# A change to a kernel

A Trainium2 kernel in Tile. Each change is traced through the code before it is run; then its result is given, and at the end why.

## The inputs

From the reference program:

~~~python
D_MODEL = 1024
BATCH = 1
SEQ = 1024
DEPTH = 1
ROPE_THETA = 10000.0
RMS_EPS = 1e-6
NEG_INF = -1e30
MLA_HEADS = 8
MLA_Q_RANK = 256
MLA_KV_RANK = 128
MLA_NOPE_DIM = 64
MLA_ROPE_DIM = 32
MLA_V_DIM = 64
MLA_QK_DIM = MLA_NOPE_DIM + MLA_ROPE_DIM
MLA_WIDTH = MLA_HEADS * MLA_V_DIM
Q_BLOCK = 128
DIL_CONFIGS = ((128, 1), (512, 4), (2048, 16))
DIL_GROUPS = len(DIL_CONFIGS)
DIL_HEADS_PER_GROUP = 8
DIL_HEAD_DIM = 64
DIL_HEADS = DIL_GROUPS * DIL_HEADS_PER_GROUP
DIL_QKV_WIDTH = DIL_HEADS * DIL_HEAD_DIM
DIL_WIDTH = DIL_HEADS_PER_GROUP * DIL_HEAD_DIM
IN_SPLITS = (MLA_Q_RANK, MLA_KV_RANK, MLA_ROPE_DIM, MLA_WIDTH,
             DIL_QKV_WIDTH, DIL_QKV_WIDTH, DIL_QKV_WIDTH, DIL_WIDTH,
             D_MODEL, D_MODEL)
IN_WIDTH = sum(IN_SPLITS)
kernel_name = "hybrid_mla_dilated_gated_encoder"
_drawn_inputs = setup_inputs
def setup_inputs(seed: int = 0) -> dict:
    key = jax.random.key(seed)
    ks = jax.random.split(key, 14)
    f32 = jnp.float32
    def normal(k, shape, fan_in):
        return jax.random.normal(k, shape, f32) * fan_in ** -0.5
    def gain(k, shape):
        return 1.0 + 0.02 * jax.random.normal(k, shape, f32)
    x = jax.random.normal(ks[0], (BATCH, SEQ, D_MODEL), f32)
    positions = jnp.broadcast_to(jnp.arange(SEQ, dtype=jnp.int32)[None, :], (BATCH, SEQ))
    return {
        "x": x,
        "positions": positions,
        "attn_norm_g": gain(ks[1], (DEPTH, D_MODEL)),
        "w_in": normal(ks[2], (DEPTH, D_MODEL, IN_WIDTH), D_MODEL),
        "b_gate": 0.02 * jax.random.normal(ks[3], (DEPTH, 2 * D_MODEL), f32),
        "mla_q_norm_g": gain(ks[4], (DEPTH, MLA_Q_RANK)),
        "mla_kv_norm_g": gain(ks[5], (DEPTH, MLA_KV_RANK)),
        "w_uq": normal(ks[6], (DEPTH, MLA_Q_RANK, MLA_HEADS * MLA_QK_DIM), MLA_Q_RANK),
        "w_ukv": normal(ks[7], (DEPTH, MLA_KV_RANK, MLA_HEADS * (MLA_NOPE_DIM + MLA_V_DIM)), MLA_KV_RANK),
        "w_o_mla": normal(ks[8], (DEPTH, MLA_WIDTH, D_MODEL), MLA_WIDTH),
        "w_o_dil": normal(ks[9], (DEPTH, DIL_WIDTH, D_MODEL), DIL_WIDTH),
        "w_out": normal(ks[10], (DEPTH, D_MODEL, D_MODEL), D_MODEL),
        "final_norm_g": gain(ks[11], (D_MODEL,)),
    }
def setup_inputs(seed=0):
    import zlib
    import numpy as np
    out = dict(_drawn_inputs(seed))
    spreads = {}
    factors = {'attn_norm_g': 8.0,
     'b_gate': 21.74,
     'mla_q_norm_g': 8.0,
     'mla_kv_norm_g': 8.0,
     'final_norm_g': 8.012}
    for name, (base, spread) in spreads.items():
        noise = np.random.default_rng([zlib.crc32(name.encode()), seed]).standard_normal(out[name].shape)
        drawn = base * np.exp(spread * noise) if base else spread * noise
        out[name] = __import__('jax').numpy.asarray(drawn.astype(out[name].dtype))
    for name, factor in factors.items():
        out[name] = (out[name] * factor).astype(out[name].dtype)
    return out
~~~

## The kernel

This version passes the check below. Parts that the changes do not touch are left out, as marked.

~~~python
from contextlib import ExitStack
import numpy as np
import concourse.bacc as bacc
import concourse.bass as bass
import concourse.tile as tile
from concourse import mybir
from concourse.bass_utils import run_bass_kernel_spmd
F32 = mybir.dt.float32
F32R = mybir.dt.float32r
I32 = mybir.dt.int32
AF = mybir.ActivationFunctionType
ALU = mybir.AluOpType
AX = mybir.AxisListType
PSUM = bass.MemoryType.PSUM
DRAM = bass.MemoryType.DRAM
S = 1024
D = 1024
EPS = 1e-6
NEG = -8e30
MAGIC = 12582912.0
INV_2PI = 0.15915493667125702
C_2PI = (6.28125, 0.0019350051879882812, 3.019915981956753e-07, 2.5579538487363607e-12)
# ... lines 23 to 33 stand in the diff
ZG = (4, 5, 6, 7, 0, 1, 2, 3, *range(16, 24), *range(8, 16))
def run_all(gen):
    while True:
        try:
            next(gen)
        except StopIteration as e:
            return e.value
class Net:
# ... lines 42 to 44 left out
    def feed(self, n):
        self.owed += n
        while self.owed >= 1:
            self.owed -= 1
            if self.manual:
                next(self.fill, None)
                continue
            with self.tc.issue_after(self.anchor.ins):
                next(self.fill, None)
    def dma(self, out, in_):
        out, in_ = (x.bitcast(F32) if x.dtype == F32R else x for x in (out, in_))
        self.nc.sync.dma_start(out=out, in_=in_)
# ... lines 57 to 61 left out
    def split(self, raw, h, l, sub):
        self.nc.scalar.copy(out=h, in_=raw)
        sub.tensor_tensor(out=l, in0=raw, in1=h.bitcast(F32), op=ALU.subtract)
# ... lines 65 to 68 left out
    def wtile(self, src, wp=None, n=8, bufs=4, raw=None):
# ... lines 70 to 74 left out
        for k in range(0, n, 4):
# ... lines 76 to 78 left out
            self.split(raw[:, k:k + m], h[:, :m], l[:, :m], self.nc.gpsimd)
            w.append((h, l))
        return w
    def at(self, w, i):
        return tuple(x[:, i % 4] for x in w[i // 4])
    def proj_steps(self, w, half, pool):
        ps = pool.tile([128, 512], F32, name="pj")
        t = slice(half * 512, half * 512 + 512)
        for kc in range(8):
            self.mm3(ps, *self.at(w, kc), self.hTh[:, kc, t], self.hTl[:, kc, t], kc == 0, kc == 7)
            if kc < 7:
                yield
# ... lines 91 to 98 left out
        self.ident, self.ga, self.gq, self.hb, self.iv = c[:, 0:128], c[:, 128:136], c[:, 136:139], c[:, 139:155], c[:64, 155:156]
# ... lines 100 to 106 left out
        for _ in range(3):
# ... lines 108 to 127 left out
    def latent_proj(self, lp, wl, xp, pj):
# ... lines 129 to 135 left out
        for half in range(2):
            ps = [pj.tile([128, 512], F32, name="pj") for _ in range(4)]
# ... lines 138 to 148 left out
            for kc, t in todo:
                ts = slice(512 * half + 128 * t, 512 * half + 128 * t + 128)
# ... lines 151 to 160 left out
    def token_factors(self, xp, pp):
# ... lines 162 to 169 left out
        pt = pp.tile([128, 512], F32, name="pj")
# ... lines 171 to 222 left out
    def latents(self, up, lp, tp, pj):
# ... lines 224 to 226 left out
        for half in range(2):
# ... lines 228 to 242 left out
            for i in range(4):
                w = 128 if i < 3 else 64
                pt = pj.tile([128, 512], F32, name="pj")
# ... lines 246 to 265 left out
                ps = pj.tile([128, 512], F32, name="pj")
# ... lines 267 to 281 left out
                ps = pj.tile([128, 512], F32, name="pj")
# ... lines 283 to 288 left out
                ps = pj.tile([128, 512], F32, name="pj")
# ... lines 290 to 309 left out
            ps = pj.tile([128, 512], F32, name="pj")[:, :256]
# ... lines 311 to 335 left out
        for kc in range(4):
# ... lines 337 to 374 left out
        for kc in range(4):
            self.mm3(out, w[0][:, kc], w[1][:, kc], act[0][:, kc], act[1][:, kc], k < 4 and kc == 0, k in (1, 4, 5, 6) and kc == 3, skip=True)
    def block_steps(self, n, item, ps, tp):
# ... lines 378 to 381 left out
        def copied(i, x):
            tmp[i] = tp.tile([128, 512], F32, name="st_c", bufs=2)
            act.copy(out=tmp[i], in_=x)
# ... lines 385 to 387 left out
        add = lambda x, i: v.tensor_tensor(out=x, in0=x, in1=tmp[i], op=ALU.add)
# ... lines 389 to 397 left out
        _, g, quad, which = item
# ... lines 399 to 401 left out
        st = {}
# ... lines 403 to 408 left out
        def rope(half, pa, pb):
# ... lines 410 to 412 left out
            def sines():
                for i, x in enumerate((pb, pa)):
                    m.append(tp.tile([128, 512], F32, name=f"rope_m{i}"))
# ... lines 416 to 436 left out
        def low(half, o):
            if g < 2:
                for i in range(2):
                    x, y = views(half, i, o[i])
                    v.tensor_tensor(out=y[1], in0=x, in1=y[0].bitcast(F32), op=ALU.subtract)
# ... lines 442 to 458 left out
        put(11, lambda: low(0, (b, c)))
        put(12, lambda: high(1, (d, a)))
        put(12, lambda: store(0))
        put(12, lambda: low(1, (d, a)))
        put(13, lambda: store(1))
        return steps
    def blocks(self, items, tp, pp):
# ... lines 466 to 469 left out
        steps, ps = {}, {}
# ... lines 471 to 476 left out
        with self.tc.manual_schedule():
            for x in range(1, places + 14):
                n, k = divmod(x - 1, 7)
                j = x - 1
                if j < places:
                    if k == 0:
                        ps[n] = {c: pp.tile([128, 512], F32, name=f"st_{c}{n % 2}") for c in "abcd"}
# ... lines 484 to 499 left out
    def piece(self, src, j, half, zj, br, x, z):
# ... lines 501 to 504 left out
        self.split(x, br[0][:, j, c], br[1][:, j, c], self.nc.gpsimd)
    def fillers(self):
        nc, tc, a = self.nc, self.tc, self.a
        todo = [(j, half) for j in range(4) for half in range(2)]
        with tc.tile_pool(name="zt", reuse_waits="tile", bufs=2, side="right") as tp:
            z_tile = lambda: tp.tile([128, 512], F32, name="zg_z")
            t_tile = lambda: tp.tile([128, 512], F32, name="zg_t")
            tiles = ZG
            src = lambda n: a["wt"][T_ZM + tiles[n]]
            raw, ahead = self.raw, self.ahead
# ... lines 515 to 529 stand in the diff
                for half in range(2):
                    ps = self.pj.tile([128, 512], F32, name="pj")
                    t = slice(half * 512, half * 512 + 512)
                    for kc in range(8):
                        self.mm3(ps, *self.at(w, kc), self.hTh[:, kc, t], self.hTl[:, kc, t], kc == 0, kc == 7)
                        if half == 0 and kc == 0 and n + 2 < len(tiles):
# ... lines 536 to 551 stand in the diff
                    yield
            while todo:
                while not self.dil_done:
                    yield
# ... lines 556 to 558 left out
        right = lambda name, stack, bufs=1: stack.enter_context(tc.tile_pool(name=name, reuse_waits="tile", bufs=bufs, side="right"))
# ... lines 560 to 567 left out
        for dt in range(8):
            if dt % 2 == 0:
                w = self.wtile(a["wod"][dt // 2])
            for half in range(2):
                c = slice(512 * half, 512 * half + 512)
                t, ps = yield from self.o_proj(1, dt, half, w, dt % 2 * 4, range(4), self.brd, t_tile(), self.pj)
                m1[dt, half] = self.m1_pool.tile([128, 512], F32, name=f"m1_{dt}{half}")
                nc.vector.scalar_tensor_tensor(out=m1[dt, half], in0=t, scalar=1.0, in1=ps, op0=ALU.add, op1=ALU.mult)
# ... lines 576 to 578 left out
                yield
        while todo:
            while todo[0][0] >= self.mla_done:
                yield
            j, h2 = todo.pop(0)
            self.piece(self.ma, j, h2, j, self.brm, x_tile(), t_tile())
        for dt in range(8):
            if dt % 2 == 0:
                w = self.wtile(a["wom"][dt // 2], n=6)
            for half in range(2):
                c = slice(512 * half, 512 * half + 512)
                t, ps = yield from self.o_proj(0, dt, half, w, dt % 2 * 3, range(3), self.brm, t_tile(), self.pj)
                nc.vector.scalar_tensor_tensor(out=t, in0=t, scalar=1.0, in1=ps, op0=ALU.add, op1=ALU.mult)
                nc.gpsimd.tensor_tensor(out=m1[dt, half], in0=t, in1=m1[dt, half], op=ALU.add)
                self.early.append((half, dt))
                yield
                if self.stop:
                    return
    def o_proj(self, i, dt, half, w, w0, js, br, t, pp, w3=None):
        c = slice(512 * half, 512 * half + 512)
        ps = pp.tile([128, 512], F32, name="pj")
        self.dma(t, self.gt[8 * i + dt][:, c])
        for j in js:
            wh, wl = self.at(w3, dt) if j == 3 and w3 else self.at(w, w0 + j)
            self.mm3(ps, wh, wl, br[0][:, j, c], br[1][:, j, c], j == js[0], j == js[-1])
            if j < js[-1]:
                yield
        return t, ps
    def mla_attention(self, ap, pp):
        nc = self.nc
        v = nc.vector
        for pair in range(4):
            num = [self.bp.tile([128, 512], F32, name=f"num{i}") for i in range(2)]
            nm = ap.tile([128, 2, 8], F32, name="m_nm", bufs=2)
            den = ap.tile([128, 2, 8], F32, name="m_den", bufs=2)
            for hh in range(2):
                h = pair * 2 + hh
# ... lines 616 to 620 left out
                    self.dma(q[64 + 16 * c:80 + 16 * c], self.qr[c][16 * h:16 * h + 16])
                self.dma(k[0:64], self.kn[64 * h:64 * h + 64])
                self.dma(k[64:96], self.kp)
                self.dma(vv, self.mv.rearrange("(c p) x -> p c x", p=128)[:, :, 128 * h:128 * h + 128])
                for u in range(4):
                    if u % 2 == 0:
                        av = pp.tile([128, 512], F32, name="av", bufs=NB_AV)
                    P = []
                    for b2 in range(2):
                        qb = u * 2 + b2
                        qs = slice(128 * qb, 128 * qb + 128)
                        s = self.sp2.tile([128, S], F32, name="s_mla")
                        for kb in range(2):
                            ks = slice(512 * kb, 512 * kb + 512)
                            self.anchor = self.mm3(s[:, ks], q[:, 0, qs], q[:, 1, qs], k[:, 0, ks], k[:, 1, ks], True, True)
                        v.tensor_reduce(out=nm[:, hh, qb:qb + 1], in_=s, axis=AX.X, op=ALU.max, negate=True)
                        self.feed(FEED[0])
                        p = self.p_first.pop() if self.p_first else self.bp.tile([128, S], F32, name="p", bufs=3)
                        nc.scalar.activation(out=p, in_=s, func=AF.Exp, bias=nm[:, hh, qb:qb + 1], accum_out=den[:, hh, qb:qb + 1])
                        P.append(p)
                    if hh and u % 2:
                        r = self.mla_factors(pair, u // 2, den, ap, pp)
                    a_out = av[:, 256 * (u % 2):256 * (u % 2) + 256]
                    for cp in range(4):
                        pt = pp.tile([128, 512], F32, name="pt", bufs=NB_PT)
                        for c2 in range(2):
                            for b2 in range(2):
                                kc = cp * 2 + c2
                                o = c2 * 256 + b2 * 128
                                self.anchor = nc.tensor.transpose(pt[:, o:o + 128], P[b2][:, 128 * kc:128 * kc + 128], self.ident)
                        self.feed(FEED[1])
                        ph = ap.tile([128, 512], F32R, name="pt_h", bufs=2)
                        pl = ap.tile([128, 512], F32R, name="pt_l", bufs=2)
                        self.split(pt, ph, pl, v)
# ... lines 655 to 659 left out
                    if u % 2 == 1:
                        self.av_sum(av, num[u // 2][64 * hh:64 * hh + 64], ap)
                        if hh:
                            if pair == 3:
                                while self.brm is None:
                                    next(self.fill)
                            self.mla_finish(pair, u // 2, num, r, ap)
            self.mla_done = pair + 1
    def mla_factors(self, pair, half, den, ap, pp):
        nc = self.nc
        v = nc.vector
        d = ap.tile([128, 2, 4], F32, name="m_d", bufs=2)
        v.tensor_scalar(out=d, in0=den[:, :, 4 * half:4 * half + 4], scalar1=2.0, scalar2=None, op0=ALU.mult)
# ... lines 673 to 679 stand in the diff
        for hh in range(2):
            self.dma(r[64 * hh:64 * hh + 64], self.mr[pair, half, hh].partition_broadcast(64))
        return r
    def mla_finish(self, pair, half, num, r, ap):
# ... lines 684 to 690 left out
        z = ap.tile([128, 512], F32, name="bc", bufs=NB_BC)
        self.dma(z, self.zs[3][:, c])
        nc.gpsimd.tensor_tensor(out=z, in0=z, in1=r, op=ALU.mult)
        nc.vector.tensor_tensor(out=x, in0=x, in1=z, op=ALU.mult)
# ... lines 695 to 701 stand in the diff
            i0, i1 = view(i0), view(i1)
        nc.vector.tensor_tensor(out=out, in0=i0, in1=i1, op=ALU.add)
    def soft_block(self, s, mask, p, st, g, hh, b):
        nc = self.nc
        nm, den = st[:, g, 0, hh, b:b + 1], st[:, g, 1, hh, b:b + 1]
        nc.vector.tensor_tensor_reduce(out=p, in0=s, in1=mask, op0=ALU.add, op1=ALU.min, scale=-0.125, scalar=3e38, accum_out=nm)
        nc.scalar.activation(out=p, in_=p, func=AF.Exp, scale=-1.0, bias=nm, accum_out=den)
    def dil_head(self, pair, g, hh, st, nums, ap, dx, pp):
        nc = self.nc
        mm = nc.tensor.matmul
        h = 2 * pair + hh
        out = slice(64 * hh, 64 * hh + 64)
# ... lines 714 to 726 left out
        def unit(u):
            x = {}
            def scores():
# ... lines 730 to 737 stand in the diff
                    if g == 0:
                        qs, kb = slice(128 * b, 128 * b + 128), k[:, 128 * b:128 * b + 256]
                    else:
# ... lines 741 to 751 stand in the diff
                for n, (c, i) in enumerate(order):
                    nc.tensor.transpose(pt[:, 128 * n:128 * n + 128], x["p"][:, 256 * i + 128 * c:256 * i + 128 * c + 128], self.ident)
                if g == 0:
                    t0 = 128 * (u // 2 * 9 + 1 + 4 * (u % 2))
# ... lines 756 to 768 stand in the diff
                            r = y.rearrange("p (s q) -> p s q", q=128)[:, s0]
# ... lines 770 to 790 stand in the diff
        v = nc.vector
        mm = nc.tensor.matmul
        o = {}
        def load_qk():
            q = o["q"] = self.op.tile([128, 2, 8, 2, 64], F32, name="op_b", bufs=2)
            k = o["k"] = self.op.tile([128, 2, 8, 64], F32, name="op_a", bufs=2)
            for hh in range(2):
                h = 2 * pair + hh
                for e in range(2):
                    r, c = slice(64 * e, 64 * e + 64), slice(512 * e, 512 * e + 512)
                    nc.gpsimd.memset(q[r, hh, :, 1 - e], 0.0)
                    self.dma(q[r, hh, :, e], self.dq[2][h].rearrange("c r p t -> (c r) (p t)")[:, c].rearrange("r (b m) -> r b m", b=8))
                    self.dma(k[r, hh], self.dk[2][h].rearrange("c r p t -> (c r) (p t)")[:, c].rearrange("r (b m) -> r b m", b=8))
        def load_v():
            vz = o["v"] = self.op.tile([128, 16, 2, 64], F32, name="op_c", bufs=2)
            for hh in range(2):
                r, c = slice(64 * hh, 64 * hh + 64), slice(128 * pair + 64 * hh, 128 * pair + 64 * hh + 64)
                nc.gpsimd.memset(vz[r, :, 1 - hh], 0.0)
                self.dma(vz[r, :, hh], self.dv[2].rearrange("(j u) x -> j u x", u=16)[:, :, c])
        def unit(u):
# ... lines 811 to 827 stand in the diff
                    c = slice(128 * i, 128 * i + 128)
# ... lines 829 to 848 stand in the diff
        for pair in range(4):
            st, nums = {}, {}
            for g in range(2):
                for hh in range(2):
                    items.append(self.dil_head(pair, g, hh, st, nums, ap, dx, pp))
            items.append(self.dil_classes(pair, st, nums, ap, dx, pp))
            ends[len(items) - 1] = self.combine(pair, st, nums, ap, dx, pp)
        for n, it in enumerate(items):
            for k, x in enumerate(it[2]):
                units.append((*x, n if k == len(it[2]) - 1 else None))
        for it in items[:2]:
            it[0]()
# ... lines 861 to 888 stand in the diff
        nc = self.nc
        v = nc.vector
        o = {}
# ... lines 892 to 898 left out
            if g == 0:
                return w
            return w.rearrange("p h (m c) -> p h m c", c=DIL[g])
# ... lines 902 to 908 stand in the diff
            sn = o["sn"] = dx.tile([16, 3, 4, 64], F32, name="c_sn", bufs=1)
            for g in range(3):
                n = DIL[g]
                src = self.sd[pair, g].rearrange("a h t -> (a h t)")
                self.dma(sn[:, g].rearrange("p q (c m) -> p (q c) m", c=n), src.rearrange("(y x m) -> x y m", y=4 * n, x=16))
        def differences():
            w = o["w"] = dx.tile([16, 4, 2, 64], F32, name="c_w", bufs=1)
# ... lines 916 to 918 left out
            for g in range(3):
                v.tensor_tensor(out=wv(g, g), in0=wv(3, g), in1=nat(0, g), op=ALU.subtract)
        def exponents():
            nc.scalar.activation(out=o["w"][:, 0:3], in_=o["w"][:, 0:3], func=AF.Exp)
        def factors():
            w = o["w"]
            dd = o["d"] = dx.tile([16, 3, 2, 64], F32, name="c_d", bufs=1)
            for g in range(3):
                x = dd[:, g] if g == 0 else dd[:, g].rearrange("p h (m c) -> p h m c", c=DIL[g])
                v.tensor_tensor(out=x, in0=wv(g, g), in1=nat(1, g), op=ALU.mult)
            v.tensor_tensor(out=dd[:, 0], in0=dd[:, 0], in1=dd[:, 1], op=ALU.add)
            v.tensor_tensor(out=dd[:, 0], in0=dd[:, 0], in1=dd[:, 2], op=ALU.add)
        def quotients():
# ... lines 932 to 937 left out
        def spread(half, gs):
            c = slice(512 * half, 512 * half + 512)
            for g in gs:
                r = o[g, half] = ap.tile([128, 512], F32, name="bc", bufs=NB_BC)
                for h in range(2):
                    self.dma(r[64 * h:64 * h + 64], self.rr[pair, 2 * g + h, c].partition_broadcast(64))
        def weighted(half, gs):
            c = slice(512 * half, 512 * half + 512)
            for g in gs:
                v.tensor_tensor(out=nums[g][:, c], in0=nums[g][:, c], in1=o[g, half], op=ALU.mult)
                if g:
# ... lines 949 to 957 stand in the diff
        with tc.tile_pool(name="w3", reuse_waits="tile", bufs=1) as w3p, tc.tile_pool(name="wo", reuse_waits="tile", bufs=1) as wp, tc.tile_pool(name="mg", reuse_waits="tile", bufs=1) as mp:
            w3 = self.wtile(a["wom3"], wp=w3p, bufs=2)
            oh = wp.tile([128, 8, D], F32R, name="wout_h")
# ... lines 961 to 966 left out
            for half in range(2):
                left = [dt for dt in range(8) if (half, dt) not in order]
                a1, a2 = ([dt for dt in left if early(half, dt) == e] for e in (False, True))
                order += [(half, x) for _, x in sorted([((i + .5) / len(y), x) for y in (a1, a2) for i, x in enumerate(y)])]
# ... lines 971 to 973 left out
            for half, dt in order:
                c = slice(512 * half, 512 * half + 512)
                t = mp.tile([128, 512], F32, name="gate", bufs=5)
                if not early(half, dt):
                    if dt // 2 not in w:
                        w[dt // 2] = self.wtile(a["wom"][dt // 2], n=6)
                    t, ps = run_all(self.o_proj(0, dt, half, w[dt // 2], dt % 2 * 3, range(4), self.brm, t, pp, w3))
                else:
                    t, ps = run_all(self.o_proj(0, dt, half, None, 0, [3], self.brm, t, pp, w3))
                v.scalar_tensor_tensor(out=t, in0=t, scalar=1.0, in1=ps, op0=ALU.add, op1=ALU.mult)
                nc.gpsimd.tensor_tensor(out=t, in0=t, in1=self.m1[dt, half], op=ALU.add)
                mh[dt, half] = self.m1_pool.tile([128, 512], F32R, name=f"m1_{dt}{half}")
                self.split(t, mh[dt, half], ml[:, dt, c], v)
# ... lines 987 to 989 left out
                self.split(raw, oh[:, kc, cs], ol[:, kc, cs], v)
            self.brm_pool.close()
            with tc.tile_pool(name="fin", reuse_waits="tile", bufs=2) as tp:
# ... lines 993 to 995 left out
                for t in range(8):
                    ts = slice(128 * t, 128 * t + 128)
                    x = tp.tile([128, D], F32, name="x_res")
                    self.dma(x, a["x"][ts, :])
# ... lines 1000 to 1002 left out
                    for i, (lo, hi) in enumerate(zip(cuts, cuts[1:])):
                        cs = slice(lo, hi)
                        ps = pp.tile([128, 512], F32, name="pj")[:, :hi - lo]
                        for n, kc in enumerate(done[t // 4]):
                            self.mm3(ps, mh[kc, t // 4][:, 128 * (t % 4):128 * (t % 4) + 128], ml[:, kc, ts], oh[:, kc, cs], ol[:, kc, cs], n == 0, n == 7)
                        v.scalar_tensor_tensor(out=x[:, cs], in0=ps, scalar=0.5, in1=x[:, cs], op0=ALU.mult, op1=ALU.add)
                        nc.scalar.activation(out=y[:, cs], in_=x[:, cs], func=AF.Square, accum_out=ss[:, i:i + 1])
                        nc.gpsimd.tensor_tensor(out=x[:, cs], in0=x[:, cs], in1=gf[:, cs], op=ALU.mult)
                        if i == 0:
                            v.tensor_scalar(out=ss[:, 0:1], in0=ss[:, 0:1], scalar1=0.5 / D, scalar2=0.5 * EPS, op0=ALU.mult, op1=ALU.add)
                        else:
                            v.scalar_tensor_tensor(out=ss[:, i:i + 1], in0=ss[:, i:i + 1], scalar=0.5 / D, in1=ss[:, i - 1:i], op0=ALU.mult, op1=ALU.add)
# ... lines 1015 to 1019 left out
    def run(self):
        tc, nc = self.tc, self.nc
        with ExitStack() as ctx:
# ... lines 1023 to 1030 left out
            self.zs, self.gt = dt("s_zs", (8, 128, S)), dt("s_gt", (16, 128, S))
            self.ma, self.da = dt("s_ma", (4, 128, S)), dt("s_da", (4, 128, S))
            self.mr, self.sd, self.rr = dt("s_mr", (4, 2, 2, 512)), dt("s_sd", (4, 3, 2, 2, S)), dt("s_rr", (4, 6, S))
            cp = ctx.enter_context(tc.tile_pool(name="const", reuse_waits="tile", bufs=1))
# ... lines 1035 to 1040 left out
            self.wp = ctx.enter_context(tc.tile_pool(name="wp", reuse_waits="tile", bufs=2, side="right"))
            hp = self.ht_pool.enter_context(tc.tile_pool(name="ht", reuse_waits="tile", bufs=1, side="right"))
            self.R = hp.tile([128, S], F32, name="R")
            self.hTh = hp.tile([128, 8, S], F32R, name="hT_h")
            self.hTl = hp.tile([128, 8, S], F32R, name="hT_l")
            with tc.tile_pool(name="wpx", reuse_waits="tile", bufs=2, side="right") as self.wpx, tc.tile_pool(name="cosd", reuse_waits="tile", bufs=1, side="right") as dpool, ExitStack() as sums:
                with tc.tile_pool(name="pj_a", reuse_waits="tile", bufs=NB_A, space=PSUM) as pj, tc.tile_pool(name="dvp", reuse_waits="tile", bufs=3, side="right") as vp:
                    with tc.tile_pool(name="lp", reuse_waits="tile", bufs=1) as lp, tc.tile_pool(name="pj_l", reuse_waits="tile", bufs=8 - NB_A, space=PSUM) as pl:
                        with tc.tile_pool(name="wl", reuse_waits="tile", bufs=1) as wl, tc.tile_pool(name="xp", reuse_waits="tile", bufs=3) as xp:
                            self.latent_proj(lp, wl, xp, pj)
# ... lines 1051 to 1057 left out
                        with tc.tile_pool(name="cosm", reuse_waits="tile", bufs=1) as mpool, tc.tile_pool(name="up", reuse_waits="tile", bufs=1) as lp:
# ... lines 1059 to 1061 left out
                            with tc.tile_pool(name="lt", reuse_waits="tile", bufs=2) as tp:
                                self.latents(up, lp, tp, pl)
                            self.dil_v(0, 0, vp, pj)
                            self.dil_v(0, 1, vp, pj)
                    sp = sums.enter_context(tc.tile_pool(name="sums", reuse_waits="tile", bufs=1))
                    with tc.tile_pool(name="bs", reuse_waits="tile", bufs=1) as tp:
                        self.block_sums(sp, tp)
                        self.dil_v(1, 0, vp, pj)
                    for g, quad in ((1, 1), (2, 0), (2, 1)):
                        self.dil_v(g, quad, vp, pj)
                    for x in (self.cos_d, self.sin_d):
                        for half in range(2):
                            c = slice(512 * half, 512 * half + 512)
                            nc.gpsimd.tensor_tensor(out=x[:, c], in0=x[:, c], in1=self.R[:, c], op=ALU.mult)
# ... lines 1076 to 1081 left out
                with tc.tile_pool(name="dt", reuse_waits="tile", bufs=1, side="right") as tp, tc.tile_pool(name="st", reuse_waits="tile", bufs=1, space=PSUM) as pp:
                    self.blocks([(T_QK + (g * 2 + quad) * 4 + which * 2, g, quad, which) for quad in range(2) for g in range(3) for which in range(2)], tp, pp)
            at = ExitStack()
            pp = ctx.enter_context(tc.tile_pool(name="at", reuse_waits="tile", bufs=1, space=PSUM))
            self.dil_done, self.mla_done, self.brm, self.early, self.stop = False, 0, None, [], False
            self.manual, self.whole = True, False
# ... lines 1088 to 1094 stand in the diff
                    with tc.manual_schedule():
# ... lines 1096 to 1105 stand in the diff
                    self.brd = [self.bp.tile([128, 4, S], F32R, name=f"brd_{c}") for c in "hl"]
                    self.dil_done = True
                    self.mla_attention(ap, pp)
                    self.stop = True
                    for _ in self.fill:
                        pass
            at.close()
            with tc.tile_pool(name="yo", reuse_waits="tile", bufs=5, space=PSUM) as py:
                self.output(py)
            self.end_pools.close()
def _layout(inputs):
# ... lines 1117 to 1124 left out
    for g in range(3):
        for quad in range(2):
            for base in (928, 2464):
                for c in range(2):
                    tiles.append(np.concatenate([base + (g * 8 + quad * 4 + j) * 64 + c * 32 + ar(32) for j in range(4)]))
# ... lines 1130 to 1140 left out
    mask = lambda m: f(np.where(m, np.float32(0), np.float32(NEG)).astype(np.float32))
# ... lines 1142 to 1176 left out
~~~

## The check

Each version is built for the chip and then run in the instruction-level simulator with its race detector on. The run must end, and the outputs must be finite and agree with the reference within bounds. A version can fail by a data race, a semaphore race, a deadlock, NaN or inf, wrong values, a read of memory that it has not written, or a refusal by the build. The simulator fills memory that was never written with NaN and refuses most reads of bytes that still belong to an earlier tile. Tile gives a tile its slot at its first write; tiles of one tag take their slots in the order in which the code first writes them, while other ready work may be reordered; a deadlock over slots is found when the kernel is built. The race detector takes semaphore waits and drains, with what follows from them, as order. Queue order serves between TensorE's matmuls and transposes, except in the row-tile case below; on another engine it does not order a compute instruction's write after an earlier compute instruction's read, whatever the distance. It also counts as data races, when nothing orders them, two engines on one PSUM bank and 32-partition quadrant, reads included; two matmuls from different row tiles of one tiling mode into one bank and quadrant; and two Pool instructions in which different Q7 cores both read or both write the same 16 partitions, the cores being counted from each operand's start partition. A wait on an engine's compute instruction covers its earlier compute instructions. Most reads of SBUF or PSUM bytes last written under another tensor's name are refused, padding included.

## Change 1, to the kernel above

~~~diff
--- before.py
+++ after.py
@@ -23,11 +23,11 @@
 PI_LO = 3.1415925
 QK_SCALE = float(np.float32(96.0 ** -0.5))
 FIRST_FEED = 19
-DIL_FEED = ((1.65, 1.6), (1.25, 1.2), (2.5, 2.5), (1.5, 1.5))
-FEED = (1.0, 1.0)
-NB_BC = 6
+DIL_FEED = (1.43, 1.43, 2.5, 2)
+FEED = (0.95, 0.95)
+NB_BC = 5
 NB_A = 6
-NB_S, NB_PT, NB_AV = 3, 2, 1
+NB_S, NB_PT, NB_AV = 2, 2, 1
 DIL = (1, 4, 16)
 T_ZM, T_QK = 0, 24
 LEAD = 5
@@ -515,15 +515,15 @@
             def after(i, half, ps):
                 z, t = z_tile(), t_tile()
                 c = slice(half * 512, half * 512 + 512)
-                nc.vector.tensor_tensor(out=z, in0=ps, in1=self.R[:, c], op=ALU.mult)
+                yield nc.vector.tensor_tensor(out=z, in0=ps, in1=self.R[:, c], op=ALU.mult)
                 if i < 8:
-                    nc.scalar.activation(out=t, in_=z, func=AF.Tanh, scale=0.5)
+                    yield nc.scalar.activation(out=t, in_=z, func=AF.Tanh, scale=0.5)
                     nc.gpsimd.tensor_tensor(out=t, in0=t, in1=z, op=ALU.mult)
-                    nc.gpsimd.tensor_tensor(out=t, in0=t, in1=z, op=ALU.add)
+                    yield nc.gpsimd.tensor_tensor(out=t, in0=t, in1=z, op=ALU.add)
                     self.dma(self.zs[i][:, c], t)
                 else:
-                    nc.scalar.activation(out=t, in_=z, func=AF.Tanh, scale=0.5, bias=self.hb[:, i - 8:i - 7])
-                    self.dma(self.gt[i - 8][:, c], t)
+                    yield nc.scalar.activation(out=t, in_=z, func=AF.Tanh, scale=0.5, bias=self.hb[:, i - 8:i - 7])
+                    yield self.dma(self.gt[i - 8][:, c], t)
             self.tail = None
             for n, i in enumerate(tiles):
                 w = ahead
@@ -536,16 +536,15 @@
                             raw.append(self.wload(src(n + 2)))
                         if half == 0 and kc == 4 and n + 1 < len(tiles):
                             ahead = self.wtile(None, raw=raw.pop(0))
-                        if kc == 0 and self.tail:
-                            self.tail()
-                            self.tail = None
+                        if kc % 2 == 0 and self.tail:
+                            next(self.tail, None)
                         self.whole = kc == 7
                         if kc < 7:
                             yield
                     if self.manual:
-                        self.tail = lambda i=i, half=half, ps=ps: after(i, half, ps)
+                        self.tail = after(i, half, ps)
                     else:
-                        after(i, half, ps)
+                        self.tail = run_all(after(i, half, ps))
                     if self.dil_done and todo:
                         j, h2 = todo.pop(0)
                         self.piece(self.da, j, h2, 4 + j, self.brd, z_tile(), t_tile())
@@ -673,7 +672,7 @@
         v.reciprocal(out=d, in_=d)
         tp = pp.tile([128, 512], F32, name="pt", bufs=NB_PT)
         nc.tensor.transpose(tp[:8, :128], d.rearrange("p h b -> p (h b)"), self.ident)
-        ds = ap.tile([128, 512], F32, name="av_t", bufs=1)[:8, :128]
+        ds = ap.tile([128, 512], F32, name="av_t", bufs=2)[:8, :128]
         nc.scalar.copy(out=ds, in_=tp[:8, :128])
         self.dma(self.mr[pair, half].rearrange("h (b t) -> (h b) t", t=128), ds)
         r = ap.tile([128, 512], F32, name="bc", bufs=NB_BC)
@@ -695,7 +694,7 @@
         self.split(x, self.brm[0][:, 3, c], self.brm[1][:, 3, c], nc.vector)
     def av_sum(self, av, out, ap, view=None):
         nc = self.nc
-        t = ap.tile([128, 512], F32, name="av_t", bufs=1)[:64]
+        t = ap.tile([128, 512], F32, name="av_t", bufs=2)[:64]
         nc.scalar.copy(out=t, in_=av[64:128])
         i0, i1 = av[0:64], t
         if view is not None:
@@ -730,8 +729,7 @@
                 q, k = o["q"], o["k"]
                 if "st" not in st:
                     st["st"] = dx.tile([128, 3, 2, 2, 8], F32, name="d_st", bufs=2)
-                s = self.sp.tile([128, 512], F32, name="s_ps", bufs=NB_S)
-                p = x["p"] = dx.tile([128, 512], F32, name="p", bufs=3)
+                s = x["s"] = self.sp.tile([128, 512], F32, name="s_ps", bufs=NB_S)
                 for i in range(2):
                     b = u * 2 + i
                     c = slice(256 * i, 256 * i + 256)
@@ -741,11 +739,19 @@
                         qs, kb = slice(512 * i + 128 * u, 512 * i + 128 * u + 128), k[:, :S].rearrange("p (x r m) -> p r x m", x=2, r=4)[:, u]
                     mm(s[:, c], q[:, 0, qs], kb, start=True, stop=False)
                     mm(s[:, c], q[:, 1, qs], kb, start=False, stop=True)
+            def maxima():
+                p = x["p"] = dx.tile([128, 512], F32, name="p", bufs=3)
                 for i in range(2):
                     b = u * 2 + i
                     c = slice(256 * i, 256 * i + 256)
                     mask = self.mask0[1 if b == 0 else 2 if b == 7 else 0] if g == 0 else self.mask1[i]
-                    self.soft_block(s[:, c], mask, p[:, c], st["st"], g, hh, b)
+                    nc.vector.tensor_tensor_reduce(out=p[:, c], in0=x["s"][:, c], in1=mask, op0=ALU.add, op1=ALU.min, scale=-0.125, scalar=3e38, accum_out=st["st"][:, g, 0, hh, b:b + 1])
+            def exponentials():
+                for i in range(2):
+                    b = u * 2 + i
+                    p = x["p"][:, 256 * i:256 * i + 256]
+                    nm, den = (st["st"][:, g, y, hh, b:b + 1] for y in range(2))
+                    nc.scalar.activation(out=p, in_=p, func=AF.Exp, scale=-1.0, bias=nm, accum_out=den)
             def transposes():
                 pt = pp.tile([128, 512], F32, name="pt", bufs=NB_PT)
                 order = ((0, 0), (1, 0), (0, 1), (1, 1)) if g == 0 else ((0, 0), (0, 1), (1, 0), (1, 1))
@@ -756,13 +762,17 @@
                     x["t"] = [y[:, t0:t0 + 512] for y in self.pt0]
                 else:
                     x["t"] = [ap.tile([128, 512], F32R, name=f"pt_{c}", bufs=2) for c in "hl"]
-                self.split(pt, *x["t"], nc.vector)
+                x["pt"] = pt
+                nc.scalar.copy(out=x["t"][0], in_=pt)
+            def low():
+                h, l = x["t"]
+                nc.vector.tensor_tensor(out=l, in0=x["pt"], in1=h.bitcast(F32), op=ALU.subtract)
             def values():
                 vv = o["v"]
                 if g == 0:
                     if u % 2 == 0:
                         return
-                    av = pp.tile([128, 512], F32, name="av", bufs=NB_AV)
+                    av = o["av"] = self.avp.tile([128, 512], F32, name="av2", bufs=2)
                     z = u // 2 * 9
                     for c, (w, s0) in enumerate(((0, slice(z + 1, z + 10, 8)), (0, slice(z + 2, z + 4)), (1, slice(z + 4, z + 6)), (2, slice(z + 6, z + 8)), (2, slice(z, z + 9, 8)))):
                         for n, y in enumerate(self.pt0):
@@ -770,21 +780,28 @@
                             mm(av[:, 128 * w:128 * w + 256], vv[:, 2 * u - 2 + c], r, start=c == 0 and n == 0, stop=c == 4 and n == 1, skip_group_check=True)
                 else:
                     if u % 2 == 0:
-                        o["av"] = pp.tile([128, 512], F32, name="av", bufs=NB_AV)
+                        o["av"] = self.avp.tile([128, 512], F32, name="av2", bufs=2)
                     av = o["av"]
                     for c in range(2):
                         for n, y in enumerate(x["t"]):
                             mm(av[:, 256 * (u % 2):256 * (u % 2) + 256], vv[:, 2 * u + c], y[:, 256 * c:256 * c + 256], start=c == 0 and n == 0, stop=c == 1 and n == 1)
+            def copied():
+                if u % 2:
+                    t = x["av"] = o["av"], ap.tile([128, 512], F32, name="av_t", bufs=2)[:64]
+                    nc.scalar.copy(out=t[1], in_=t[0][64:128])
+            def result():
                 if u % 2 == 0:
                     return
                 if g not in nums:
                     nums[g] = dx.tile([128, S], F32, name="num", bufs=4)
+                y = x["av"][0][0:64], x["av"][1]
                 if g == 0:
-                    self.av_sum(av, nums[g][out, 512 * (u // 2):512 * (u // 2) + 512], ap)
+                    n = nums[g][out, 512 * (u // 2):512 * (u // 2) + 512]
                 else:
-                    nv = nums[g][out].rearrange("p (m r) -> p r m", r=4)
-                    self.av_sum(av, nv[:, u - 1:u + 1], ap, lambda y: y.rearrange("p (r m) -> p r m", r=2))
-            return scores, transposes, values
+                    n = nums[g][out].rearrange("p (m r) -> p r m", r=4)[:, u - 1:u + 1]
+                    y = [z.rearrange("p (r m) -> p r m", r=2) for z in y]
+                nc.vector.tensor_tensor(out=n, in0=y[0], in1=y[1], op=ALU.add)
+            return scores, maxima, exponentials, transposes, low, values, copied, result
         return load_qk, load_v, [(g, *unit(u)) for u in range(4)]
     def dil_classes(self, pair, st, nums, ap, dx, pp):
         nc = self.nc
@@ -811,17 +828,20 @@
             x = {}
             b4 = slice(4 * u, 4 * u + 4)
             def scores():
-                nm, den = (st["st"][:, 2, i].rearrange("p h b -> p b h") for i in range(2))
                 s = self.sp.tile([128, 512], F32, name="s_ps", bufs=NB_S)
-                s4 = s.rearrange("p (b h m) -> p b h m", b=4, h=2)
+                s4 = x["s"] = s.rearrange("p (b h m) -> p b h m", b=4, h=2)
                 for i in range(4):
                     for hh in range(2):
                         mm(s4[:, i, hh], o["q"][:, hh, 4 * u + i].rearrange("p e m -> p (e m)"), o["k"][:, hh, 4 * u + i], start=True, stop=True)
+            def maxima():
+                s4 = x["s"]
+                nm = st["st"][:, 2, 0].rearrange("p h b -> p b h")
                 v.tensor_reduce(out=nm[:, b4], in_=s4, axis=AX.X, op=ALU.max, negate=True)
                 p = x["p"] = dx.tile([128, 512], F32, name="p", bufs=3)
                 p4 = x["p4"] = p.rearrange("p (b h m) -> p b h m", b=4, h=2)
                 v.tensor_tensor(out=p4, in0=s4, in1=nm[:, b4].unsqueeze(3).to_broadcast([128, 4, 2, 64]), op=ALU.add)
-                nc.scalar.activation(out=p, in_=p, func=AF.Exp, scale=0.125)
+            def exponentials():
+                nc.scalar.activation(out=x["p"], in_=x["p"], func=AF.Exp, scale=0.125)
             def transposes():
                 pt = pp.tile([128, 512], F32, name="pt", bufs=NB_PT)
                 for i in range(4):
@@ -829,20 +849,22 @@
                     nc.tensor.transpose(pt[:, c], x["p"][:, c], self.ident)
                 ph = x["t"] = ap.tile([128, 512], F32, name="pt_h", bufs=2)
                 nc.scalar.copy(out=ph, in_=pt)
-                nm, den = (st["st"][:, 2, i].rearrange("p h b -> p b h") for i in range(2))
+            def low():
+                den = st["st"][:, 2, 1].rearrange("p h b -> p b h")
                 v.tensor_reduce(out=den[:, b4], in_=x["p4"], axis=AX.X, op=ALU.add)
                 if u:
                     v.tensor_scalar(out=st["st"][:, 2, 0], in0=st["st"][:, 2, 0], scalar1=0.125, scalar2=None, op0=ALU.mult)
             def values():
-                av = pp.tile([128, 512], F32, name="av", bufs=NB_AV)
+                av = x["av"] = self.avp.tile([128, 512], F32, name="av2", bufs=2)
                 for i in range(8):
                     c = slice(64 * i, 64 * i + 64)
                     mm(av[:, c], o["v"][:, 8 * u + i].rearrange("p h d -> p (h d)"), x["t"][:, c], start=True, stop=True)
+            def result():
                 if 2 not in nums:
                     nums[2] = dx.tile([128, S], F32, name="num", bufs=4)
                 nv = nums[2].rearrange("p (j c) -> p c j", c=16)
-                v.tensor_copy(nv[:, 8 * u:8 * u + 8], av.rearrange("p (c j) -> p c j", c=8))
-            return scores, transposes, values
+                v.tensor_copy(nv[:, 8 * u:8 * u + 8], x["av"].rearrange("p (c j) -> p c j", c=8))
+            return scores, maxima, exponentials, transposes, low, values, lambda: None, result
         return load_qk, load_v, [(2, *unit(u)) for u in range(2)]
     def dil_attention(self, ap, dx, pp):
         items, units, ends = [], [], {}
@@ -861,28 +883,34 @@
             it[1]()
         later = {}
         N = len(units)
-        for t in range(-2, N + 10):
-            if t == -2:
-                for _ in range(FIRST_FEED):
-                    next(self.fill)
-            if 0 <= t < N:
-                units[t][2]()
+        def do(k, what):
+            if 0 <= k < N:
+                units[k][1 + what]()
+        for _ in range(FIRST_FEED):
+            next(self.fill)
+        for t in range(-2, N + 11):
             g = units[min(max(t, 0), N - 1)][0] if t <= N else 3
-            self.feed(DIL_FEED[g][0])
+            do(t, 3)
+            do(t + 2, 0)
+            do(t + 2, 1)
+            do(t, 4)
             if t + 2 < N:
-                _, scores, _, _, last = units[t + 2]
-                scores()
+                last = units[t + 2][-1]
                 if last is not None and last + 2 < len(items):
                     items[last + 2][0]()
-            self.feed(DIL_FEED[g][1])
+            self.feed(DIL_FEED[g])
+            do(t - 2, 6)
+            do(t + 2, 2)
+            do(t - 2, 7)
+            self.feed(DIL_FEED[g])
+            do(t - 1, 5)
             if 1 <= t <= N:
-                last = units[t - 1][4]
-                units[t - 1][3]()
+                last = units[t - 1][-1]
                 if last is not None:
                     if last + 2 < len(items):
                         items[last + 2][1]()
                     for k, f in ends.get(last, {}).items():
-                        later.setdefault(t + k, []).append(f)
+                        later.setdefault(t + 1 + k, []).append(f)
             for f in later.pop(t, []):
                 f()
     def combine(self, pair, st, nums, ap, dx, pp):
@@ -902,7 +930,7 @@
         def statistics():
             tp = pp.tile([128, 512], F32, name="pt", bufs=NB_PT)
             nc.tensor.transpose(tp[:96, :128], st["st"].rearrange("p g a h b -> p (g a h b)"), self.ident)
-            ts = ap.tile([128, 512], F32, name="av_t", bufs=1)[:96, :128]
+            ts = ap.tile([128, 512], F32, name="av_t", bufs=2)[:96, :128]
             nc.scalar.copy(out=ts, in_=tp[:96, :128])
             self.dma(self.sd[pair].rearrange("g a h (b t) -> (g a h b) t", t=128), ts)
         def by_token():
@@ -949,9 +977,9 @@
                     nc.gpsimd.tensor_tensor(out=nums[0][:, c], in0=nums[0][:, c], in1=nums[g][:, c], op=ALU.add)
             if half and 2 in gs:
                 self.dma(self.da[pair], nums[0])
-        return {0: statistics, 1: by_token, 3: differences, 4: lambda: (exponents(), factors()), 5: quotients,
-                6: lambda: (spread(0, range(3)), spread(1, range(3))),
-                8: lambda: weighted(0, range(3)), 9: lambda: weighted(1, range(3))}
+        return {-1: statistics, 0: by_token, 3: differences, 4: lambda: (exponents(), factors()), 5: quotients,
+                6: lambda: (spread(0, range(3)), spread(1, (0, 1))),
+                8: lambda: (weighted(0, (0, 1)), spread(1, (2,))), 9: lambda: (weighted(0, (2,)), weighted(1, (0,))), 10: lambda: weighted(1, (1, 2))}
     def output(self, pp):
         nc, a, tc = self.nc, self.a, self.tc
         v = nc.vector
@@ -1088,7 +1116,7 @@
             self.fill = self.fillers()
             with tc.tile_pool(name="op", reuse_waits="tile", bufs=1) as self.op, tc.tile_pool(name="ap", reuse_waits="tile", bufs=1) as ap:
                 with tc.tile_pool(name="dx", reuse_waits="tile", bufs=1) as dx, tc.tile_pool(name="at_s", reuse_waits="tile", bufs=1, space=PSUM) as self.sp, \
-                        tc.tile_pool(name="pj_b", reuse_waits="tile", bufs=2, space=PSUM) as self.pj:
+                        tc.tile_pool(name="pj_b", reuse_waits="tile", bufs=2, space=PSUM) as self.pj, tc.tile_pool(name="av_b", reuse_waits="tile", bufs=2, space=PSUM) as self.avp:
                     self.pt0 = [dx.tile([128, 19 * 128], F32R, name=f"pt0_{c}") for c in "hl"]
                     for x in self.pt0:
                         nc.gpsimd.memset(x.bitcast(F32).rearrange("p (s q) -> p s q", q=128)[:, 0:19:9], 0.0)
@@ -1096,10 +1124,8 @@
                         self.dil_attention(ap, dx, pp)
                         while not self.whole:
                             next(self.fill)
-                        if self.tail:
-                            self.tail()
-                            self.tail = None
-                        self.manual = False
+                        run_all(self.tail)
+                        self.manual, self.tail = False, None
                 self.pj = at.enter_context(tc.tile_pool(name="pj_c", reuse_waits="tile", bufs=1, space=PSUM))
                 with tc.tile_pool(name="brd", reuse_waits="tile", bufs=1) as self.bp, tc.tile_pool(name="at_s2", reuse_waits="tile", bufs=2, space=PSUM) as self.sp2:
                     self.p_first = [self.bp.tile([128, S], F32, name="p", bufs=3)]
~~~

### Trace

1. The hunks in order.
 - Constants: `DIL_FEED` becomes flat, `NB_BC` 6 to 5, `NB_S` 3 to 2; `NB_PT, NB_AV` stay 2, 1.
 - `after` becomes a generator, and `self.tail` holds it.
 - `next(self.tail, None)` runs at even `kc`; the non-manual path uses `run_all`.
 - `av_t` goes from 1 to 2 bufs in `mla_factors`, `av_sum` and `statistics`.
 - The `dil_head` and `dil_classes` units are split into eight parts; their values go to `self.avp` tag `av2`, bufs 2.
 - `dil_attention` gets a new order, `range(-2, N + 11)` and key `t + 1 + k`.
 - `combine` gets keys -1 to 10.
 - `run` opens PSUM pool `av_b`; the tail is drained by `run_all(self.tail)`.

2. Filler tail. A gate `after` has yields at the multiply, the tanh and the DMA; an `i < 8` one yields at the multiply, the tanh and the add, then does its DMA on the fourth `next`. Even `kc` gives 0, 2, 4, 6, so four calls, enough for the trailing `self.dma(self.zs[i]...)`. The tail is replaced after `kc == 7`, when the previous one is exhausted or has only its return left. `pj_b` has 2 banks: the tail's `ps` is read by the multiply at `kc` 0 of the next half, which writes the other bank. `z_tile` and `t_tile` are taken at the first `next`, not at creation, so each pair is written soon after. In the non-manual path `run_all` returns None, so `self.tail` is falsy. This part closes.

3. Drain. Can `run_all(self.tail)` meet None? The loop `while not self.whole` stops after the yield following a half, and by then `self.tail = after(...)` has been set in manual mode. `whole` is True at `kc == 7` and there is no yield there, only the later one. Whether the fill has reached the tiles by then follows from `FIRST_FEED` = 19 calls. An exhausted generator also gives StopIteration with value None, so it is safe.

4. Dilated unit order. At turn t: transposes of unit t, scores and maxima of t+2, low of t, feed, copied of t-2, exponentials of t+2, result of t-2, feed, values of t-1. Indices with `units[k][1 + what]`: 0 scores, 1 maxima, 2 exponentials, 3 transposes, 4 low, 5 values, 6 copied, 7 result. They match the returned tuple. For unit 0: scores at t=-2, exponentials at -2, transposes at 0, low at 0, values at 1, result at 2. Each follows its producer.

5. Slots. `p` has bufs 3: units t, t+1 and t+2 are live, and transposes of t come before maxima of t+2 writes a third. `s_ps` has 2: `scores(t+2)` needs the bank of unit t, whose maxima ran at turn t-2. `pt` has 2: one per turn, read by copy and `low` in the same turn. `pt_h` and `pt_l` have 2: written at t, read at t+1. For g == 0, `av2` is written at odd u; for g == 1 from even u to odd u, result two turns after transposes; two banks alternate. For classes, both units write one each: values of t-1 are issued after result of t-2, which leaves one free. The slots do not cycle.

6. Operands. `nc.vector.tensor_tensor(out=n, in0=y[0], in1=y[1])` has one PSUM input and one SBUF input, so it is legal. The `low` subtraction likewise reads `x["pt"]` in PSUM and `h` in SBUF. `t[1]` is a 64-partition slice at 0, written by `scalar.copy` from `t[0][64:128]`. The precedence of `t = x["av"] = o["av"], ap.tile(...)[:64]` yields a pair, as used.

7. SBUF. `bc` drops one [128, 512] fp32 slot (2048 bytes) and `av_t` gains one (2048 bytes), both in `ap`. The net is 0. `DIL_FEED` is indexed by `g` up to 3 and has four entries.

8. `bc` demand in `combine`. Key 6 takes 3 + 2 = 5 slots. Key 8 frees two by `weighted(0, (0, 1))` before `spread(1, (2,))` takes one. It fits in 5.

9. PSUM banks in the dilated phase. Pool `at` is opened through `ctx` before `fillers` and stays open through attention. Its tags are `pt` with bufs 2 (dilated and MLA) and `av` with bufs `NB_AV` = 1. The dilated code no longer uses `av`, but `mla_attention` still has `av = pp.tile([128, 512], F32, name="av", bufs=NB_AV)` on the same `pp`. Each tile is 512 × 4 = 2048 bytes, one bank.
 - Before: 2 + 1 (`at`) + 3 (`s_ps`) + 2 (`pj_b`) = 8.
 - After: 2 + 1 (`at`) + 2 (`s_ps`) + 2 (`pj_b`) + 2 (`av_b`) = 9.
 - MLA: 2 + 1 + 1 (`pj_c`) + 2 × 2 (`s_mla`) = 8.
 The Trainium skill's page "PSUM — Partial Sum Buffer" gives 8 banks of 2 KiB per partition. With every pool holding the space of all its tags while open, the dilated phase is one bank over.

10. Could the idle `av` bank be lent out until MLA starts? Only if a pool reserved space tag by tag as tags appear. The kernel closes `pj_b` with 2 bufs and reopens `pj_c` with 1, and opens right-side pools late, which is how code behaves when an open pool holds its space. No printed line shows a lazily placed tag, so this remains the one doubt.

11. End of the schedule. The last unit N-1 is seen at t = N (`1 <= t <= N`). Its `ends` go to `t + 1 + k`: k = -1 gives N, popped in the same turn, and k = 9 gives N+10. k = 10 gives N+11. `range(-2, N + 11)` ends at N+10. Previously k = 9 gave N+9, the last turn of `range(-2, N + 10)`. So for pair 3 `weighted(1, (1, 2))` never runs, and nothing after the loop empties `later`.

12. What is lost: `if half and 2 in gs: self.dma(self.da[pair], nums[0])`. Key 9's half-1 call has gs (0,), and the half-0 calls fail `half`. So `da[3]` is never stored. `piece(self.da, 3, ...)` later takes that region as its source, which would be a read of unwritten DRAM in the simulator. Pairs 0 to 2 have later turns and do store theirs.

13. Weighing. Two faults stand. The missing store is certain in any version that builds, and would appear as an unwritten read. The nine-bank total is met earlier, when space is allotted at build, and rests on an open pool holding all its tags. A pass is nearly excluded by step 11 alone. The forecast is a build refusal for lack of PSUM space, with the unwritten read of `da[3]` as the alternative.

Verdict before the run: the build refuses it (chance of passing: 2 in 100).

### Result

The version was refused by the build.

~~~text
ValueError: Not enough space for pool "av_b" with 4 kb per partition, max_allocated=0 in MemoryType.PSUM. There was 1 banks left
  Pool allocated at kernel.py:1119
  line 1201, in kernel: r = run_bass_kernel_spmd(program(arrays), [arrays], core_ids=[0])
  line 1197, in program: Net(tc, a).run()
  line 1050, in run: with ExitStack() as ctx:
~~~

## Trying a fix

Step 9 found it: `at` 3, `at_s` 2 and `pj_b` 2 leave the message's 1 bank, while `av_b` asks 4 kb, two banks. The idle `av` tag must leave `at`, so attention gets its own pool. Step 11's lost store is mended too, by folding key 10 into key 9.

~~~diff
--- before.py
+++ after.py
@@ -624,5 +624,5 @@
                 for u in range(4):
                     if u % 2 == 0:
-                        av = pp.tile([128, 512], F32, name="av", bufs=NB_AV)
+                        av = self.avp.tile([128, 512], F32, name="av", bufs=NB_AV)
                     P = []
                     for b2 in range(2):
@@ -980,5 +980,5 @@
         return {-1: statistics, 0: by_token, 3: differences, 4: lambda: (exponents(), factors()), 5: quotients,
                 6: lambda: (spread(0, range(3)), spread(1, (0, 1))),
-                8: lambda: (weighted(0, (0, 1)), spread(1, (2,))), 9: lambda: (weighted(0, (2,)), weighted(1, (0,))), 10: lambda: weighted(1, (1, 2))}
+                8: lambda: (weighted(0, (0, 1)), spread(1, (2,))), 9: lambda: (weighted(0, (2,)), weighted(1, range(3)))}
     def output(self, pp):
         nc, a, tc = self.nc, self.a, self.tc
@@ -1128,5 +1128,6 @@
                         self.manual, self.tail = False, None
                 self.pj = at.enter_context(tc.tile_pool(name="pj_c", reuse_waits="tile", bufs=1, space=PSUM))
-                with tc.tile_pool(name="brd", reuse_waits="tile", bufs=1) as self.bp, tc.tile_pool(name="at_s2", reuse_waits="tile", bufs=2, space=PSUM) as self.sp2:
+                with tc.tile_pool(name="brd", reuse_waits="tile", bufs=1) as self.bp, tc.tile_pool(name="av_c", reuse_waits="tile", bufs=NB_AV, space=PSUM) as self.avp, \
+                        tc.tile_pool(name="at_s2", reuse_waits="tile", bufs=2, space=PSUM) as self.sp2:
                     self.p_first = [self.bp.tile([128, S], F32, name="p", bufs=3)]
                     self.brd = [self.bp.tile([128, 4, S], F32R, name=f"brd_{c}") for c in "hl"]
~~~

Dilated banks become 2 + 2 + 2 + 2 = 8, attention 2 + 1 + 1 + 4 = 8. Key 9 runs at N + 10, the last turn. It also frees the old `num` tiles before the next pair's `nums[1]` asks for one of 4 slots; key 10 came after that request in the same turn. SBUF totals are unchanged. The left-out lines and the reordered schedule, never yet run, remain the risk. Chance of passing: 83 in 100.

The patched version passed the check.

The pass confirms that the build now places every pool, and that the patched version meets the check; it was not run on a chip. The patch cures the fault for the check. "The idle `av` tag must leave `at`" overstates: `av_b` and `av2` with one buffer would also total 8 banks. The key 9 edit gives up the separate turn for `weighted(1, (1, 2))`, and no run tested it alone.

## Why change 1 failed

The rule comes from the message, with the bank count of the Trainium skill's PSUM page: an open pool holds the space of all its tags, including one first used much later. Before the change the dilated phase took its value tiles from that same `av` tag, so the bank was in use in both phases and the sum was exactly 8.

The code shows two more faults, which no run showed. Work queued by turn offset runs only if the offset lands inside the loop's range, and key 9 was the largest offset before the change and landed on the last turn. Under `manual_schedule`, a tile whose tag has no free slot waits for the last use of an older tile, so where that use and the write are on the same engine, the use has to be issued first. Before the change the last `weighted` call for a pair came a turn before the next pair's `nums[1]` was first written.

On a chip. The build refuses this version, so no program exists and nothing reaches a chip.

The trace in hindsight. The forecast was right. Step 9 decided it, and its counts of 9 and 8 banks recount correctly. The message also settles the doubt in step 10: the idle `av` bank is not lent out.

Step 5 says of `pt` "one per turn". That is false on turns where `statistics` runs beside a unit's transposes, since it takes a second `pt` tile. It also says that `low` reads `pt`, which is false for the class units, whose `low` reads `x["p4"]`.

Steps 11 and 12 hold in the code, but no run showed the missing store of `da[3]`, since the build stopped first. The patched version does not have that fault, because its last key is 9.

Step 5 also ends with "The slots do not cycle", but it never counts `num`, which has bufs 4, and there that claim is false. A pair has 18 units, so key 10 of pair 0 lands on turn 29. In that same turn `result` of unit 27 runs first and writes the fifth `num` tile. The three `num` tiles of pair 0 are still to be read by `weighted(1, (1, 2))`, and the fourth slot holds the next pair's first tile, so that write waits on work issued after it under `manual_schedule`. This also was not run. Step 13 misses it too: by the code, with only the banks mended, the build would meet this deadlock before any unwritten read of `da[3]`. In the patched version key 9 lands on turn 28, before that write.

To carry over. When a change adds a PSUM pool, sum the banks of every pool open at that point, counting each open pool's every tag, also one whose only remaining user comes in a later phase. When work is queued by turn offset, check that the largest offset still falls inside the loop's range, and, under `manual_schedule`, that the last reads of each tile are issued before the write that needs its slot.
